# A change to a kernel

A Trainium2 kernel in Tile. Each change is traced through the code before it is run; then its result is given, and at the end why.

## The inputs

From the reference program:

~~~python
D_MODEL = 2048
BATCH = 1
SEQ = 256
DEPTH = 1
EPS = 1e-6
A_HEADS = 16
A_KV_HEADS = 4
A_HEAD_DIM = 64
A_WIDTH = A_HEADS * A_HEAD_DIM
A_KV_WIDTH = A_KV_HEADS * A_HEAD_DIM
WINDOW = 128
BLOCK = 128
ROT_DIM = A_HEAD_DIM // 4
ROPE_THETA = 500000.0
B_HEADS = 8
B_KEY_DIM = 128
B_VAL_DIM = 128
B_KEY_WIDTH = B_HEADS * B_KEY_DIM
B_WIDTH = B_HEADS * B_VAL_DIM
CHUNK = 64
FF_DIM = 5632
PLE_DIM = 256
SPLITS = (A_WIDTH, A_KV_WIDTH, A_KV_WIDTH, B_KEY_WIDTH, B_KEY_WIDTH, B_WIDTH, B_WIDTH, D_MODEL, D_MODEL)
IN_DIM = A_WIDTH + 2 * A_KV_WIDTH + 2 * B_KEY_WIDTH + 2 * B_WIDTH + 2 * D_MODEL
kernel_name = "hybrid_swa_sink_hgrn2_macaron_ple"
_drawn_inputs = setup_inputs
def setup_inputs(seed: int = 0) -> dict:
    key = jax.random.key(seed)
    ks = jax.random.split(key, 24)
    def nrm(k, shape, fan_in):
        return jax.random.normal(k, shape, jnp.float32) * fan_in ** -0.5
    def gain(k, shape):
        return 1.0 + 0.02 * jax.random.normal(k, shape, jnp.float32)
    return {
        "x": jax.random.normal(ks[0], (BATCH, SEQ, D_MODEL), jnp.float32),
        "p": jax.random.normal(ks[1], (DEPTH, BATCH, SEQ, PLE_DIM), jnp.float32),
        "positions": jnp.broadcast_to(jnp.arange(SEQ, dtype=jnp.int32), (BATCH, SEQ)),
        "ffn1_norm": gain(ks[2], (DEPTH, D_MODEL)),
        "ffn1_w_gate": nrm(ks[3], (DEPTH, D_MODEL, FF_DIM), D_MODEL),
        "ffn1_w_up": nrm(ks[4], (DEPTH, D_MODEL, FF_DIM), D_MODEL),
        "ffn1_w_down": nrm(ks[5], (DEPTH, FF_DIM, D_MODEL), FF_DIM),
        "mix_norm": gain(ks[6], (DEPTH, D_MODEL)),
        "w_in": nrm(ks[7], (DEPTH, D_MODEL, IN_DIM), D_MODEL),
        "attn_sinks": 0.5 * jax.random.normal(ks[8], (DEPTH, A_HEADS), jnp.float32),
        "hgrn_lower_bound": 0.1 * jax.random.normal(ks[9], (DEPTH + 1, B_KEY_WIDTH), jnp.float32),
        "hgrn_norm": gain(ks[10], (DEPTH, B_WIDTH)),
        "w_up_a": nrm(ks[11], (DEPTH, A_WIDTH, D_MODEL), A_WIDTH),
        "w_up_b": nrm(ks[12], (DEPTH, B_WIDTH, D_MODEL), B_WIDTH),
        "w_out": nrm(ks[13], (DEPTH, D_MODEL, D_MODEL), D_MODEL),
        "ffn2_norm": gain(ks[14], (DEPTH, D_MODEL)),
        "ffn2_w_gate": nrm(ks[15], (DEPTH, D_MODEL, FF_DIM), D_MODEL),
        "ffn2_w_up": nrm(ks[16], (DEPTH, D_MODEL, FF_DIM), D_MODEL),
        "ffn2_w_down": nrm(ks[17], (DEPTH, FF_DIM, D_MODEL), FF_DIM),
        "ple_norm": gain(ks[18], (DEPTH, D_MODEL)),
        "ple_w_gate": nrm(ks[19], (DEPTH, D_MODEL, D_MODEL), D_MODEL),
        "ple_w_proj": nrm(ks[20], (DEPTH, PLE_DIM, D_MODEL), PLE_DIM),
        "final_norm": gain(ks[21], (D_MODEL,)),
    }
def setup_inputs(seed=0):
    import zlib
    import numpy as np
    out = dict(_drawn_inputs(seed))
    spreads = {}
    factors = {'ffn1_norm': 6.663,
     'mix_norm': 6.206,
     'attn_sinks': 200.0,
     'hgrn_lower_bound': 8.0,
     'hgrn_norm': 24.31,
     'ffn2_norm': 25.191,
     'ple_norm': 200.0,
     'final_norm': 21.088,
     'p': 3.05,
     'ple_w_gate': 13.026,
     'ple_w_proj': 3.04}
    for name, (base, spread) in spreads.items():
        noise = np.random.default_rng([zlib.crc32(name.encode()), seed]).standard_normal(out[name].shape)
        drawn = base * np.exp(spread * noise) if base else spread * noise
        out[name] = __import__('jax').numpy.asarray(drawn.astype(out[name].dtype))
    for name, factor in factors.items():
        out[name] = (out[name] * factor).astype(out[name].dtype)
    return out
~~~

## The kernel

This version passes the check below. Parts that the changes do not touch are left out, as marked.

~~~python
import math
from contextlib import ExitStack
import numpy as np
import concourse.bass as bass
import concourse.tile as tile
from concourse import mybir
from concourse._compat import with_exitstack
F32 = mybir.dt.float32
F32R = mybir.dt.float32r
I32 = mybir.dt.int32
U8 = mybir.dt.uint8
AF = mybir.ActivationFunctionType
ALU = mybir.AluOpType
AX = mybir.AxisListType
P = 128
D = 2048
S = 256
KC = D // P
FF = 5632
EPS = 1e-6
LEVELS = (1, 2, 4, 8, 16, 32, 64)
AHEAD = 4
LEAD = 3
ACTS = 23
PRIO = 3000
class Operands:
    def __init__(self):
        self.plain, self.roles = {}, {}
    def plain_at(self, k):
        return self.plain[k // 4][k // 2 % 2][:, k % 2]
class Weights:
    def __init__(self, tc, pool, order, aps):
        self.tc, self.nc, self.pool = tc, tc.nc, pool
        self.order, self.aps = order, aps
        self.done = 0
        self.loaded = 0
        self.raws = {}
        self.used = 0
        self.ready = {}
        self.delayed = []
        self.queues = [[], []]
    def later(self, n, fn):
        self.delayed.append([n, fn])
    def pump(self):
        for d in self.delayed:
            d[0] -= 1
        due = [d for d in self.delayed if d[0] <= 0]
        self.delayed = [d for d in self.delayed if d[0] > 0]
        for _, fn in due:
            fn()
        for q, width in zip(self.queues, (1, 2)):
            for task in q[:width]:
# ... lines 53 to 56 left out
    def drain(self):
        while self.delayed or any(self.queues):
            self.pump()
    def tile(self, tag, i, bufs, dt=F32R):
        return self.pool.tile([P, 1024], dt, tag=tag, name=f"{tag}{i}", bufs=bufs)
    def load(self, parts=1):
# ... lines 63 to 65 left out
        if key[0] == "S":
            _, first, second, q, role = key
            if role > 3:
                return
            (name, nb), kg = ((first, 2 * q), (first, 2 * q + 1), (second, 2 * q + 1), (second, 2 * q))[role]
            idx = (kg, nb)
        else:
            name, idx = key
        src = self.aps[name]
        for j in idx:
            src = src[j]
        with self.tc.high_priority(offset=PRIO if i > 12 else 0):
            raw = self.raws[i] = self.tile("raw", i, 8, F32)
            n = 1024 // parts
            for p in range(parts):
                c = slice(p * n, (p + 1) * n)
                self.nc.sync.dma_start(raw[:, c], src[:, c])
    def prep(self, parts=1):
        nc = self.nc
        i = self.done
        self.done += 1
        while self.loaded < min(i + 1 + (LEAD if i > 12 else 0), len(self.order)):
            self.load(parts)
        key = self.order[i]
        add = lambda out, a, b: nc.vector.tensor_tensor(out, a, b, op=ALU.add)
        with self.tc.high_priority(offset=PRIO if i > 12 else 0):
            role = key[-1] if key[0] == "S" else 0
            raws = [self.raws.get(i - role + k) for k in range(4)]
            src = raws[(0, 1, 2, 0, 2, 3, 1)[role]]
            if role == 3:
                b11, b21, b22, b12 = raws
                add(b22, b12, b22)
                add(b12, b11, b12)
                add(b11, b11, b22)
            elif role == 6:
                add(raws[1], raws[1], raws[0])
            hi, lo = self.tile("whi", i, 5), self.tile("wlo", i, 5)
            n = 1024 // parts
            for p in range(parts):
                c = slice(p * n, (p + 1) * n)
                nc.scalar.copy(hi[:, c], src[:, c])
                nc.vector.tensor_tensor(lo[:, c], src[:, c], hi[:, c].bitcast(F32), op=ALU.subtract)
        if key[0] != "S":
            del self.raws[i]
        elif role == 6:
            for k in range(4):
                del self.raws[i - 6 + k]
        self.ready[i] = (hi, lo)
    def next(self, key):
        i = self.used
        assert self.order[i] == key, (self.order[i], key)
        self.used += 1
        while self.done < min(i + 1 + AHEAD, len(self.order)):
            self.prep()
        self.pump()
        return self.ready.pop(i)
FF_SLICES = (((0, 3), (0, 2)), ((3, 5), (2, 4)), ((5, 7), (4, 6)), ((7, 9), (6, 8)), ((9, 11), (8, 11)))
PATTERN = "PSPS"
PAIRS = ("w_i", "w_og", "w_qa")
MIX = (("fq", 0), ("kv", 0), ("fq", 1), ("fq", 2), ("fq", 3))
GATES = ((0, 1), (), (2,), (3,))
LATE = (3, 3, 3, 2)
def weight_order():
    order = []
    def add(name, *idx):
        order.append((name, tuple(idx)))
    def block(name, nb, kg1=8, kg0=0):
        for kg in range(kg0, kg1):
            add(name, kg, nb)
    def ffn(n):
        for (a, b), (da, db) in FF_SLICES:
            for c in range(a, b):
                g, u = f"ffn{n}_gate", f"ffn{n}_up"
                if n == 1 and c == 0:
                    block(g, c)
                    block(u, c)
                    continue
                for q, kind in enumerate(PATTERN):
                    if kind == "S":
                        order.extend(("S", (g, c), (u, c), q, role) for role in range(7))
                    else:
                        order.extend((v, (2 * q + k, c)) for k in range(2) for v in (g, u))
            for nb in range(4):
                block(f"ffn{n}_down", nb, 2 * db, 2 * da)
    def pair(first, second):
        for q, kind in enumerate(PATTERN):
            if kind == "S":
                order.extend(("S", first, second, q, role) for role in range(7))
            else:
                order.extend((name, (2 * q + k, nb)) for k in range(2) for name, nb in (first, second))
    ffn(1)
    for name in PAIRS:
        pair((name, 0), (name, 1))
    for what, j in MIX:
        if what == "fq":
            for h in (2 * j, 2 * j + 1):
                for w in ("w_f", "w_q"):
                    for hh in range(2):
                        add(w, h, hh)
        else:
            block("w_kv", j)
    for nb in range(4):
        for g in GATES[nb]:
            block("w_ga", g)
            block("w_gb", g)
        block("w_ua", nb, 4)
        block("w_ub", nb, 4)
    for nb in (0, 2):
        pair(("w_out", nb), ("w_out", nb + 1))
    ffn(2)
    block("ple_proj", 0, 1)
    block("ple_proj", 1, 1)
    pair(("ple_gate", 0), ("ple_gate", 1))
    for nb in (2, 3):
        block("ple_proj", nb, 1)
        block("ple_gate", nb)
    return order
@with_exitstack
def decoder_layer(ctx: ExitStack, tc: tile.TileContext, io, out):
    nc = tc.nc
    const = ctx.enter_context(tc.tile_pool(name="const", bufs=1))
    sb = ctx.enter_context(tc.tile_pool(name="sb", bufs=1))
    psum = ctx.enter_context(tc.tile_pool(name="psum", bufs=1, space=bass.MemoryType.PSUM))
    def acc(name):
        return psum.tile([P, 512], F32, tag="acc", name=name, bufs=4)
    def misc(shape, name):
        return psum.tile(shape, F32, tag="misc", name=name, bufs=4)
    counter = [0]
    def uid(s):
        counter[0] += 1
        return f"{s}_{counter[0]}"
    def atile(shape=(P, 2, 2, S), dt=F32R, name="act"):
        return sb.tile(list(shape), dt, tag="act", name=uid(name), bufs=ACTS)
    def etile(shape=(P, 512), name="e"):
        return sb.tile(list(shape), F32, tag="e", name=uid(name), bufs=4)
    def gtile(shape=(P, 2, S), name="g"):
        return sb.tile(list(shape), F32, tag="g", name=uid(name), bufs=3)
    ident = const.tile([P, P], F32, name="ident")
    vecs = const.tile([P, 72], F32, name="vecs")
    ones = const.tile([P, P], F32, name="ones")
    nhalf = const.tile([P, 4], F32, name="nhalf")
    nc.gpsimd.memset(nhalf, -0.5)
    nc.gpsimd.memset(ones, 1.0)
    warm = const.tile([P, 4], F32, name="warm")
    nc.scalar.activation(warm, nhalf, AF.Silu)
    nc.scalar.dma_start(vecs, io["vecs"])
    gains = {n: vecs[:, i * KC:(i + 1) * KC] for i, n in enumerate(("ffn1", "mix", "ffn2", "ple"))}
    hgain = vecs[:, 64:72]
    x = [[sb.tile([P, 512], F32, tag=f"x{t}{nb}", name=f"x{t}{nb}") for nb in range(4)] for t in range(2)]
    W = Weights(tc, sb, weight_order(), io)
    def new_hT(stage):
        return [atile(name=f"hT{stage}") for _ in range(8)]
    def split_scaled(dst, src, g, vector=False):
        if vector:
            nc.vector.tensor_scalar(dst[:, 0], src, g, None, op0=ALU.mult)
        else:
            nc.scalar.activation(dst[:, 0], src, AF.Copy, scale=g)
        nc.vector.scalar_tensor_tensor(dst[:, 1], src, g, dst[:, 0].bitcast(F32), op0=ALU.mult, op1=ALU.subtract)
    def square_sum(ss, src):
        junk = etile([P, 512], name="junk")
        nc.scalar.activation(junk[:, 0:src.shape[1]], src, AF.Square, accum_out=ss)
    def inv_rms(ss, stage):
        r = const.tile([P, ss.shape[1]], F32, name=f"rstd{stage}")
        nc.vector.tensor_reduce(r, ss, axis=AX.X, op=ALU.add)
        nc.vector.tensor_scalar(r, r, 1.0 / D, EPS, op0=ALU.mult, op1=ALU.add)
        nc.gpsimd.tensor_tensor(r, r, nhalf[:, 0:ss.shape[1]], op=ALU.pow)
        return r
    def broadcast_cols(r, stage):
        dg = gtile([P, 2, P], name="dg")
        ps = misc([P, S], uid("rb"))
        for t in range(2):
            nc.vector.tensor_scalar(dg[:, t], ident, r[:, t:t + 1], None, op0=ALU.mult)
            nc.tensor.matmul(ps[:, t * P:(t + 1) * P], ones, dg[:, t], start=True, stop=True)
        rB = sb.tile([P, S], F32, tag="rB", name=f"rB{stage}", bufs=1)
        nc.scalar.copy(rB, ps)
        return rB
    def block_a(name, nb, stat, kgs=8, kg0=0, bank=acc):
        ps = [bank(uid("pa")) for _ in range(2)]
        for j in range(kgs):
            parts = [v.rearrange("p (c n) -> p c n", c=2) for v in W.next((name, (kg0 + j, nb)))]
            mm_a(ps, parts, stat, j, (0, 1), j == kgs - 1)
        return ps
    def mm_a(ps, parts, stat, j, ts, last, cols=slice(0, 512)):
        hi, lo = (v[:, :, cols] for v in parts)
        for c in range(2):
            ks = stat(2 * j + c)
            for t in ts:
                tok = slice(t * P, (t + 1) * P)
                nc.tensor.matmul(ps[t], ks[:, 0, tok], hi[:, c], start=(j == 0 and c == 0), stop=False)
                nc.tensor.matmul(ps[t], ks[:, 1, tok], hi[:, c], start=False, stop=False)
        for c in range(2):
            ks = stat(2 * j + c)
            for t in ts:
                tok = slice(t * P, (t + 1) * P)
                nc.tensor.matmul(ps[t], ks[:, 0, tok], lo[:, c], start=False, stop=(last and c == 1))
    def chunk_b(name, f, mov, halves=2):
        ps = acc(uid("pb"))
        for j in range(halves):
            hi, lo = W.next((name, (f, j)))
            hi, lo = (v.rearrange("p (c n) -> p c n", c=8) for v in (hi, lo))
            for c0 in (0, 4):
                k = 8 * j + c0
                mm_b(ps, hi[:, c0:c0 + 4], lo[:, c0:c0 + 4], lambda c: mov(k + c), k == 0, k + 4 == 8 * halves)
        return ps
    def mm_b(ps, hi, lo, mov, first, last):
        for c in range(4 - last):
            nc.tensor.matmul(ps, hi[:, c], mov(c), start=(first and c == 0), stop=False)
        for c in range(4):
            nc.tensor.matmul(ps[:, 0:S], lo[:, c], mov(c)[:, 0], start=False, stop=False)
        if last:
            nc.tensor.matmul(ps, hi[:, 3], mov(3), start=False, stop=True)
    def evac_b(dst, ps, rB=None):
        nc.scalar.copy(dst, ps[:, S:2 * S])
        nc.vector.tensor_tensor(dst, ps[:, 0:S], dst, op=ALU.add)
        if rB is not None:
            nc.vector.tensor_tensor(dst, dst, rB, op=ALU.mult)
    def split(dst, src):
        nc.scalar.copy(dst[:, 0], src)
        nc.vector.tensor_tensor(dst[:, 1], src, dst[:, 0].bitcast(F32), op=ALU.subtract)
    def transpose_split(dst, srcs, kp):
        pt = misc([P, 2, S], uid("tp"))
        for c in range(2):
            for t in range(2):
                i = 2 * kp + c
                nc.tensor.transpose(pt[:, c, t * P:(t + 1) * P], srcs[t][:, i * P:(i + 1) * P], ident)
        with tc.high_priority(offset=PRIO + 1000):
            nc.scalar.copy(dst[:, :, 0], pt)
            nc.vector.tensor_tensor(dst[:, :, 1], pt, dst[:, :, 0].bitcast(F32), op=ALU.subtract)
    def transposed(srcs, kp, name):
        pt = misc([P, 2, S], uid(name))
        for c in range(2):
            for t in range(2):
                i = 2 * kp + c
                nc.tensor.transpose(pt[:, c, t * P:(t + 1) * P], srcs[t][:, i * P:(i + 1) * P], ident)
        return pt
    def scaled_parts(A, q, s, gain, kind):
        xs = [etile(name="xs") for _ in range(2)]
        for t in range(2):
            nc.scalar.activation(xs[t], x[t][q], AF.Copy, scale=s[:, t:t + 1])
        A.plain[q] = [atile(name="ap") for _ in range(2)]
        if kind == "S":
            full = [atile([P, 4, 2, P], F32, name="af") for _ in range(2)]
            quarter = full[0].rearrange("p (k c) t n -> p k c t n", k=2)
        for kp in range(2):
            pt = transposed(xs, kp, "tx")
            for c in range(2):
                f = 4 * q + 2 * kp + c
                if kind == "P":
                    split_scaled(A.plain[q][kp][:, c], pt[:, c], gain[:, f:f + 1])
                else:
                    nc.scalar.activation(quarter[:, kp, c], pt[:, c].rearrange("p (t n) -> p t n", t=2), AF.Copy, scale=gain[:, f:f + 1])
            if kind == "S":
                v = quarter[:, kp].rearrange("p c t n -> p c (t n)")
                dst = A.plain[q][kp]
                nc.scalar.copy(dst[:, :, 0], v)
                nc.vector.tensor_tensor(dst[:, :, 1], v, dst[:, :, 0].bitcast(F32), op=ALU.subtract)
        if kind == "P":
            return
        A.roles[q] = sum_parts(A, q, quarter, full[1])
    def role_parts(A, q):
        full, sums = (atile([P, 4, 2, P], F32, name="af") for _ in range(2))
        quarter = full.rearrange("p (k c) t n -> p k c t n", k=2)
        for kp in range(2):
            v = A.plain[q][kp].bitcast(F32)
            nc.vector.tensor_tensor(quarter[:, kp].rearrange("p c t n -> p c (t n)"), v[:, :, 0], v[:, :, 1], op=ALU.add)
        A.roles[q] = sum_parts(A, q, quarter, sums)
    def sum_parts(A, q, quarter, sums):
# ... lines 333 to 339 left out
        raw = lambda k, t: lambda c: tuple(A.plain[q][k][:, c, h, t * P:(t + 1) * P] for h in range(2))
        mix = lambda i: lambda c: (hi[:, i, c], lo[:, i, c])
        return (raw(0, 0), raw(1, 0), mix(3), mix(1), mix(2), mix(0), raw(1, 1))
    def strassen_group(first, second, A, pattern, post):
        banks = {}
        done = {}
        P1, P2, Q3, Q6, Q7, Q5, P4, PE_ = range(8)
        def bank(i):
            if i not in banks:
                banks[i] = (acc if i < 4 else misc)(*((uid("ps"),) if i < 4 else ([P, 512], uid("ps"))))
            return banks[i]
        def todo(i):
            return 6 * pattern.count("S") * (i < 7) + 12 * pattern.count("P") * (i in (P2, Q3, P4, PE_))
        def mm(i, stat, mov):
            done[i] = done.get(i, 0) + 1
            nc.tensor.matmul(bank(i), stat, mov, start=done[i] == 1, stop=done[i] == todo(i))
        def tt(out, b, other, op=ALU.add):
            nc.vector.tensor_tensor(out, banks[b], other, op=op)
        def evict():
            while steps and all(done.get(b) == todo(b) for b in steps[0][0]):
                steps.pop(0)[1]()
        g, u, tmp = (atile([P, 2, 512], F32, name="ff") for _ in range(3))
        p1, v2 = tmp[:, 0], tmp[:, 1]
        steps = {
            "p1": ((P1,), lambda: nc.scalar.copy(p1, banks[P1])),
            "g0": ((P1, P2), lambda: (tt(g[:, 0], P2, p1), post(g, 0, 0))),
            "v2": ((P1, Q6), lambda: tt(v2, Q6, p1, ALU.subtract)),
            "v3": ((Q6, Q7), lambda: tt(g[:, 1], Q7, v2)),
            "w": ((Q6, Q5), lambda: tt(u[:, 0], Q5, v2)),
            "v4": ((Q7, Q5), lambda: tt(u[:, 1], Q5, g[:, 1])),
            "g1": ((P4, Q5), lambda: (tt(g[:, 1], P4, g[:, 1], ALU.subtract), post(g, 1, 0))),
            "u0": ((Q3, Q5), lambda: (tt(u[:, 0], Q3, u[:, 0]), post(u, 0, 1))),
            "u1": ((PE_, Q5), lambda: (tt(u[:, 1], PE_, u[:, 1]), post(u, 1, 1))),
        }
        by_end = "p1 g0 v2 v3 w v4 u0 u1 g1" if pattern[-1] == "S" else "p1 v2 v3 w v4 g0 g1 u0 u1"
        steps = [steps[k] for k in by_end.split()]
        for q, kind in enumerate(pattern):
            if kind == "S":
                for role in range(7):
                    hi, lo = (v.rearrange("p (c n) -> p c n", c=2) for v in W.next(("S", first, second, q, role)))
                    for c in range(2):
                        sh, sl = A.roles[q][role](c)
                        mm(role, sh, hi[:, c])
                        mm(role, sl, hi[:, c])
                    for c in range(2):
                        mm(role, A.roles[q][role](c)[0], lo[:, c])
                    evict()
            else:
                for k in range(2):
                    for (name, nb), (b0, b1) in ((first, (P2, P4)), (second, (Q3, PE_))):
                        hi, lo = (v.rearrange("p (c n) -> p c n", c=2) for v in W.next((name, (2 * q + k, nb))))
                        for c in range(2):
                            for t, b in enumerate((b0, b1)):
                                tok = slice(t * P, (t + 1) * P)
                                mm(b, A.plain[q][k][:, c, 0, tok], hi[:, c])
                                mm(b, A.plain[q][k][:, c, 1, tok], hi[:, c])
                        for c in range(2):
                            for t, b in enumerate((b0, b1)):
                                mm(b, A.plain[q][k][:, c, 0, t * P:(t + 1) * P], lo[:, c])
                        evict()
        assert not steps
        return g, u
    def ffn(n, A, hT, r_of, on_block):
        stat = lambda k: hT[k // 2][:, k % 2]
        acts, es = {}, {}
        def to_act(c, kp):
            acts[2 * c + kp] = at = atile()
            transpose_split(at, [es[c][:, t] for t in range(2)], kp)
        def between(c, b):
            if c + 1 < b:
                acts.update({2 * c: None, 2 * c + 1: None})
                for kp in range(2):
                    W.later(3 + kp, lambda kp=kp: to_act(c, kp))
        for (a, b), (da, db) in FF_SLICES:
            for c in range(a, b):
                gate, up = f"ffn{n}_gate", f"ffn{n}_up"
                if n == 1 and c == 0:
                    pg = block_a(gate, c, stat)
                    e = es[c] = atile([P, 2, 512], F32, name="ff")
                    for t in range(2):
                        nc.scalar.copy(e[:, t], pg[t])
                    pu = block_a(up, c, stat)
                    r = r_of()
                    for t in range(2):
                        nc.scalar.activation(e[:, t], e[:, t], AF.Silu, scale=r[:, t:t + 1])
                        nc.vector.scalar_tensor_tensor(e[:, t], pu[t], r[:, t:t + 1], e[:, t], op0=ALU.mult, op1=ALU.mult)
                    between(c, b)
                    continue
                def silu(g, t, second):
                    if second:
                        return
                    nc.scalar.activation(g[:, t], g[:, t], AF.Silu, scale=1.0 if n == 1 else r_of()[:, t:t + 1])
                e, u = strassen_group((gate, c), (up, c), A, PATTERN, silu)
                for t in range(2):
                    if n == 1:
                        nc.vector.tensor_tensor(e[:, t], u[:, t], e[:, t], op=ALU.mult)
                    else:
                        nc.vector.scalar_tensor_tensor(e[:, t], u[:, t], r_of()[:, t:t + 1], e[:, t], op0=ALU.mult, op1=ALU.mult)
                es[c] = e
                between(c, b)
            late = []
            for c in range(da, b):
                for kp in range(2):
                    if 2 * c + kp in acts:
                        continue
                    late.append(lambda c=c, kp=kp: to_act(c, kp))
            for i, fn in enumerate(late):
                if i < 2:
                    fn()
                else:
                    W.later(i - 1, fn)
            for nb in range(4):
                ps = block_a(f"ffn{n}_down", nb, lambda k: acts[k // 2 + 2 * da][:, k % 2], 2 * (db - da), 2 * da)
                for t in range(2):
                    nc.vector.scalar_tensor_tensor(x[t][nb], ps[t], 0.5, x[t][nb], op0=ALU.mult, op1=ALU.add)
                if db == 11:
                    on_block(nb)
    def scaled_stage(stage, gain, first=3):
        ss = const.tile([P, 2, 4], F32, name=f"ss{stage}")
        s3 = const.tile([P, 2], F32, name=f"s3{stage}")
        v3 = const.tile([P, 2], F32, name=f"v3{stage}")
        A, left = Operands(), []
        def on_block(nb):
            for t in range(2):
                square_sum(ss[:, t, nb:nb + 1], x[t][nb])
            if nb == first - 1:
                nc.vector.tensor_reduce(v3, ss[:, :, 0:first], axis=AX.X, op=ALU.add)
                nc.vector.tensor_scalar(v3, v3, 1.0 / (512 * first), EPS, op0=ALU.mult, op1=ALU.add)
                nc.gpsimd.tensor_tensor(s3, v3, nhalf[:, 0:2], op=ALU.pow)
                nc.vector.tensor_tensor(v3, v3, s3, op=ALU.mult)
                for q in range(first):
                    W.later(1 + 2 * q, lambda q=q: scaled_parts(A, q, s3, gain, PATTERN[q]))
            if nb == 3:
                r = inv_rms(ss, stage)
                nc.vector.tensor_tensor(r, r, v3, op=ALU.mult)
                left.append(r)
                for q in range(first, 4):
                    W.later(q - 1, lambda q=q: scaled_parts(A, q, s3, gain, PATTERN[q]))
        return A, on_block, left
    hT = new_hT("f1")
    ss = const.tile([P, 2, 4], F32, name="ssf1")
    def load_xt(i):
        xt = gtile(name="xt")
        nc.sync.dma_start(xt, io["xT"][:, 2 * i:2 * i + 2, :])
        for c in range(2):
            k = 2 * i + c
            split_scaled(hT[k // 2][:, k % 2], xt[:, c], gains["ffn1"][:, k:k + 1], vector=(c == 1 and i < 3))
    def load_in_order(dst, src):
        tc.keep_in_program_order(nc.sync.dma_start(dst, src))
    load_xt(0)
    W.prep(parts=2)
    load_xt(1)
    for i in range(2, 5):
        W.prep()
        load_xt(i)
    for i in range(5, 8):
        W.later(i - 4, lambda i=i: load_xt(i))
    def load_x(t, nb):
        load_in_order(x[t][nb], io["x"][t, nb])
        square_sum(ss[:, t, nb:nb + 1], x[t][nb])
    load_in_order(ident, io["ident"])
    for nb in range(4):
        for t in range(2):
            W.later(2 + nb, lambda t=t, nb=nb: load_x(t, nb))
    first = []
    def r_first():
        if not first:
            first.append(inv_rms(ss, "f1"))
        return first[0]
    lmask = const.tile([P, 8, 64], U8, name="lmask")
    pmask = const.tile([P, P], U8, name="pmask")
    cpT = const.tile([P, 2, P], F32, name="cpT")
    sink = const.tile([P, 16], F32, name="sink")
    neg = const.tile([P, 1], F32, name="neg")
    hlb = const.tile([P, 8, 2], F32, name="hlb")
    pos = const.tile([P, 2], I32, name="pos")
    freq = const.tile([P, 8], F32, name="freq")
    lb = const.tile([P, 8], F32, name="lb")
    omlb = const.tile([P, 8], F32, name="omlb")
    cs = const.tile([P, 2, 2, 16], F32, name="cs")
    wides = []
    def load_mix_constants():
        for t_, n_ in ((cpT, "cpT"), (sink, "sink"), (hlb, "hlb"), (pos, "pos"), (freq, "freq")):
            load_in_order(t_, io[n_])
        nc.gpsimd.memset(neg, -3.0e38)
        wides.append(atile([P, 640], I32, name="wide"))
        load_in_order(wides[0], io["masks"])
    def mix_constants():
        nc.vector.tensor_copy(lmask.rearrange("p a s -> p (a s)"), wides[0][:, 0:512])
        nc.vector.tensor_copy(pmask, wides[0][:, 512:640])
        lmx = const.tile([P, 8], F32, name="lmx")
# ... lines 531 to 537 left out
        ang = const.tile([P, 2, 8], F32, name="ang")
        rnd = const.tile([P, 2, 8], F32, name="rnd")
        big = const.tile([P, 2, 8], F32, name="big")
        part = const.tile([P, 2, 8], F32, name="part")
        posf = const.tile([P, 2], F32, name="posf")
# ... lines 543 to 546 left out
        pieces = []
        rest = two_pi
        for _ in range(5):
# ... lines 550 to 554 left out
        magic = 12582912.0
        def turns(dst, src, mul):
            nc.vector.tensor_scalar(dst, src, 1.0 / (two_pi * mul), magic, op0=ALU.mult, op1=ALU.add)
            nc.vector.tensor_scalar(dst, dst, -magic, None, op0=ALU.add)
        def less(a, src, n, mul, i):
            nc.vector.scalar_tensor_tensor(a, n, -pieces[i] * mul, src, op0=ALU.mult, op1=ALU.add)
        turns(big, ang, 4096.0)
# ... lines 562 to 579 left out
    mA, on_block, mrs = scaled_stage("mx", gains["mix"])
# ... lines 581 to 584 left out
    mr = mrs[0]
    rB = []
    W.later(4, lambda: rB.append(broadcast_cols(mr, "mx")))
    mov_h = mA.plain_at
    def nat(ps, func=AF.Copy):
        d = atile([P, 2, 512], F32, name="nat")
        for t in range(2):
            nc.scalar.activation(d[:, t], ps[t], func, scale=mr[:, t:t + 1])
        return d
    out_b = [None] * 4
    out_a = [None] * 4
    def rope(q, t, heads):
        v = q.rearrange("p (h d) -> p h d", d=64)[:, 0:heads, 0:16]
        tmp = gtile([P, 2, 8, 16], name="rope")
        for i in range(2):
            nc.vector.tensor_tensor(tmp[:, i, 0:heads], v, cs[:, t, i].unsqueeze(1).to_broadcast([P, heads, 16]), op=ALU.mult)
        nc.vector.tensor_tensor(v[:, :, 0:8], tmp[:, 0, 0:heads, 0:8], tmp[:, 1, 0:heads, 8:16], op=ALU.subtract)
        nc.vector.tensor_tensor(v[:, :, 8:16], tmp[:, 0, 0:heads, 8:16], tmp[:, 1, 0:heads, 0:8], op=ALU.add)
    kvn = []
    kT = []
    def kv_block(ps):
        kds = []
        both = nat(ps)
        for t in range(2):
            n = both[:, t]
            kvn.append(n)
            rope(n, t, 4)
            kd = etile([P, 4, 2, 64], name="kd")
            nc.vector.tensor_copy(kd, n[:, 0:256].rearrange("p (h d) -> p h d", d=64).unsqueeze(2).to_broadcast([P, 4, 2, 64]))
            kds.append(kd)
        yield
        yield
        k2 = atile(dt=F32, name="kT")
        kT.extend(k2[:, i] for i in range(2))
        for t in range(2):
            pt = misc([P, 4, P], uid("kt"))
            for g in range(4):
                nc.tensor.transpose(pt[:, g], kds[t][:, g].rearrange("p a d -> p (a d)"), ident)
            for i in range(2):
                nc.scalar.copy(kT[i][:, :, t * P:(t + 1) * P], pt[:, 2 * i:2 * i + 2])
            yield
    def q_block(both, j):
        ns = [both[:, t] for t in range(2)]
        for t in range(2):
            rope(ns[t], t, 8)
        yield
        yield
        q2 = atile(dt=F32, name="qT")
        qT = [q2[:, i] for i in range(2)]
        for t in range(2):
            pt = misc([P, 4, P], uid("qt"))
            for i in range(4):
                nc.tensor.transpose(pt[:, i], ns[t][:, i * P:(i + 1) * P], ident)
            for i in range(2):
                nc.scalar.copy(qT[i][:, :, t * P:(t + 1) * P], pt[:, 2 * i:2 * i + 2])
            yield
        for i in range(2):
            for t in range(2):
                W.queues[1].append(attend(qT[i], 2 * j + i, t))
    def attend(qT, g, t):
# ... lines 645 to 660 left out
        st = sb.tile([P, 4, 4], F32, tag="stat", name=uid("st"), bufs=4)
        snk = sink[:, 4 * g:4 * g + 4]
        mx, sm, es = st[:, 0], st[:, 1], st[:, 2]
        nc.vector.tensor_reduce(mx, s, axis=AX.X, op=ALU.max)
# ... lines 665 to 700 left out
    def hgrn_scores(z, j):
# ... lines 702 to 706 left out
        nc.scalar.activation(zf, zf, AF.Sigmoid, scale=-1.0)
# ... lines 708 to 714 left out
        sc = sb.tile([P, 4, 64], F32, tag="sc", name=uid("sc"), bufs=2)
        sT = zs[:, 1].rearrange("p a (b c) -> p (a b) c", c=P)
        sX = sb.tile([P, 2, P], F32, tag="sX", name=uid("sX"), bufs=4)
# ... lines 718 to 749 left out
        for a in range(2):
            c = slice(a * 64, a * 64 + 64)
            nc.scalar.copy(sT[c, :, c], sc[c])
        ps = misc([P, 2, P], uid("lx"))
        for i in range(2):
            c = i * S
            nc.tensor.matmul(ps[:, i], k[:, c:c + P], q[:, c + P:c + S], start=True, stop=True)
        nc.scalar.copy(sX, ps)
    def hgrn_out(j):
        sT, sX = sTs.pop(j)
        po = misc([P, 4, P], uid("ho"))
        nb = j // 2
        col = [slice(((2 * j + i) % 4) * P, ((2 * j + i) % 4) * P + P) for i in range(2)]
        for i in range(2):
            nc.tensor.matmul(po[:, 2 * i], sT[:, 2 * i], vb[nb][:, 0, col[i]], start=True, stop=True)
            nc.tensor.matmul(po[:, 2 * i + 1], sT[:, 2 * i + 1], vb[nb][:, 1, col[i]], start=True, stop=False)
            nc.tensor.matmul(po[:, 2 * i + 1], sX[:, i], vb[nb][:, 0, col[i]], start=False, stop=True)
        o = etile([P, 4, P], name="ho")
        ss = sb.tile([P, 4], F32, tag="hss", name=uid("hss"), bufs=2)
        for i in range(4):
            nc.scalar.activation(o[:, i], po[:, i], AF.Square, accum_out=ss[:, i:i + 1])
        nc.vector.tensor_scalar(ss, ss, 1.0 / P, EPS, op0=ALU.mult, op1=ALU.add)
        nc.gpsimd.tensor_tensor(ss, ss, nhalf, op=ALU.pow)
        for i in range(4):
            nc.vector.scalar_tensor_tensor(o[:, i], po[:, i], ss[:, i:i + 1], og[nb][:, i % 2, col[i // 2]], op0=ALU.mult, op1=ALU.mult)
        yield
        yield
        yield
        pt = misc([P, 2, S], uid("hp"))
        for i in range(4):
            nc.tensor.transpose(pt[:, i // 2, (i % 2) * P:(i % 2) * P + P], o[:, i], ident)
        out_b[j] = atile(name="ob")
        for i in range(2):
            h = 2 * j + i
            split_scaled(out_b[j][:, i], pt[:, i], hgain[:, h:h + 1])
    pairs = {}
    for name in PAIRS:
        def post(d, t, second, func=AF.Silu if name == "w_og" else AF.Copy):
            nc.scalar.activation(d[:, t], d[:, t], func, scale=mr[:, t:t + 1])
        pairs[name] = strassen_group((name, 0), (name, 1), mA, PATTERN, post)
    vb, og = pairs["w_i"], pairs["w_og"]
    mA.roles.clear()
    for what, j in MIX:
        if what == "fq":
            z = atile(dt=F32, name="z")
            for i in range(2):
                pf = chunk_b("w_f", 2 * j + i, mov_h)
                pq = chunk_b("w_q", 2 * j + i, mov_h)
                evac_b(z[:, 0, i], pf, rB[0])
                evac_b(z[:, 1, i], pq, rB[0])
            W.queues[0].extend((hgrn_scores(z, j), hgrn_out(j)))
        else:
            W.queues[1].append(kv_block(block_a("w_kv", j, mov_h)))
            W.queues[1].extend(q_block(pairs["w_qa"][i], i) for i in range(2))
    mO = Operands()
    sga, sgb = {}, {}
    A2, on_block, left2 = scaled_stage("f2", gains["ffn2"], 2)
    for nb in range(4):
        for g in GATES[nb]:
            sga[g] = nat(block_a("w_ga", g, mov_h), AF.Sigmoid)
            sgb[g] = nat(block_a("w_gb", g, mov_h), AF.Sigmoid)
        if nb == 0:
            W.drain()
        a, b = sga.pop(nb), sgb.pop(nb)
        e = [etile(name="mg") for _ in range(2)]
        pa = block_a("w_ua", nb, lambda k: out_a[k // 2][:, k % 2], 4)
        for t in range(2):
            nc.vector.tensor_tensor(e[t], pa[t], a[:, t], op=ALU.mult)
        pb = block_a("w_ub", nb, lambda k: out_b[k // 2][:, k % 2], 4)
        for t in range(2):
            nc.vector.tensor_tensor(b[:, t], pb[t], b[:, t], op=ALU.mult)
            nc.vector.tensor_tensor(e[t], e[t], b[:, t], op=ALU.add)
        mO.plain[nb] = [atile(name="mT") for _ in range(2)]
        for kp in range(2):
            W.later(LATE[nb] + kp, lambda nb=nb, e=e, kp=kp: transpose_split(mO.plain[nb][kp], e, kp))
        if PATTERN[nb] == "S":
            W.later(LATE[nb] + 2, lambda nb=nb: role_parts(mO, nb))
    for nb in (0, 2):
        def merged(d, t, second, nb=nb):
            nc.vector.tensor_tensor(x[t][nb + second], d[:, t], x[t][nb + second], op=ALU.add)
        strassen_group(("w_out", nb), ("w_out", nb + 1), mO, PATTERN, merged)
        on_block(nb)
        on_block(nb + 1)
    pA, on_block, prs = scaled_stage("pl", gains["ple"])
    ffn(2, A2, None, lambda: left2[0], on_block)
    praw = gtile(name="praw")
    nc.scalar.dma_start(praw, io["pT"])
    pT = atile(name="pT")
    for c in range(2):
        split(pT[:, c], praw[:, c])
    fn = []
    for i in range(2):
        f_ = atile([P, 2, 512], F32, name="fn")
        for c in range(2):
            nc.scalar.dma_start(f_[:, c], io["fn"][:, (2 * i + c) * 512:(2 * i + c + 1) * 512])
            fn.append(f_[:, c])
    ss = const.tile([P, 2, 5], F32, name="ssend")
    hstat = pA.plain_at
    def gate_add(t, nb, pg, pp, c):
        sg = gtile([P, 512], name="sgp")
        nc.scalar.activation(sg[:, c], pg, AF.Sigmoid, scale=pr[:, t:t + 1])
        nc.vector.tensor_tensor(sg[:, c], pp, sg[:, c], op=ALU.mult)
        nc.vector.tensor_tensor(x[t][nb][:, c], sg[:, c], x[t][nb][:, c], op=ALU.add)
    pr = prs[0]
    proj = []
    for nb in range(2):
        pp = block_a("ple_proj", nb, lambda k: pT[:, k], kgs=1, bank=lambda n: misc([P, 512], n))
        proj.append(atile([P, 2, 512], F32, name="pp"))
        for t in range(2):
            nc.scalar.copy(proj[nb][:, t], pp[t])
    def gated(d, t, nb):
        nc.scalar.activation(d[:, t], d[:, t], AF.Sigmoid, scale=pr[:, t:t + 1])
        nc.vector.tensor_tensor(d[:, t], proj[nb][:, t], d[:, t], op=ALU.mult)
        nc.vector.tensor_tensor(x[t][nb], d[:, t], x[t][nb], op=ALU.add)
        square_sum(ss[:, t, nb:nb + 1], x[t][nb])
        nc.vector.tensor_tensor(x[t][nb], x[t][nb], fn[nb], op=ALU.mult)
    strassen_group(("ple_gate", 0), ("ple_gate", 1), pA, PATTERN, gated)
    for nb in range(2, 3):
        pp = block_a("ple_proj", nb, lambda k: pT[:, k], kgs=1, bank=lambda n: misc([P, 512], n))
        pg = block_a("ple_gate", nb, hstat)
        for t in range(2):
            gate_add(t, nb, pg[t], pp[t], slice(0, 512))
            square_sum(ss[:, t, nb:nb + 1], x[t][nb])
            nc.vector.tensor_tensor(x[t][nb], x[t][nb], fn[nb], op=ALU.mult)
    pp = block_a("ple_proj", 3, lambda k: pT[:, k], kgs=1, bank=lambda n: misc([P, 512], n))
    quads = [[(acc(uid("pa")) if t == 0 else misc([P, 512], uid("pa")))[:, 0:256] for _ in range(2)] for t in range(2)]
    halves = [slice(0, 256), slice(256, 512)]
    pieces = []
    for j in range(8):
        hi, lo = W.next(("ple_gate", (j, 3)))
        pieces.append([v.rearrange("p (c n) -> p c n", c=2) for v in (hi, lo)])
        if j < 4:
            for c in range(2):
                mm_a([quads[t][c] for t in range(2)], pieces[j], hstat, j, (0, 1), False, halves[c])
    for t in range(2):
        for c, cols in enumerate(halves):
            for j in range(4, 8):
                mm_a([q[c] for q in quads], pieces[j], hstat, j, (t,), j == 7, cols)
            with tc.high_priority(offset=2000):
                gate_add(t, 3, quads[t][c], pp[t][:, cols], cols)
        for c, cols in enumerate(halves):
            square_sum(ss[:, t, 3 + c:4 + c], x[t][3][:, cols])
            nc.vector.tensor_tensor(x[t][3][:, cols], x[t][3][:, cols], fn[3][:, cols], op=ALU.mult)
        r = inv_rms(ss[:, t:t + 1], f"end{t}")
        for nb in range(4):
            rows = out[t * P:(t + 1) * P, nb * 512:(nb + 1) * 512]
            if nb % 2 == 0:
                nc.vector.tensor_scalar(x[t][nb], x[t][nb], r[:, 0:1], None, op0=ALU.mult)
            else:
                nc.scalar.activation(x[t][nb], x[t][nb], AF.Copy, scale=r[:, 0:1])
            nc.sync.dma_start(rows, x[t][nb])
def _pack_a(w):
    k, n = w.shape
    return w.reshape(k // 256, 2, P, n // 512, 512).transpose(0, 3, 2, 1, 4).reshape(k // 256, n // 512, P, 1024)
def _pack_b(w):
    k, f = w.shape
    return w.reshape(k // 1024, 8, P, f // P, P).transpose(3, 0, 2, 1, 4).reshape(f // P, k // 1024, P, 1024)
def _masks():
    i = np.arange(P)
    s, t = i[:, None] % 64, i[None, 0:64]
    lm = [s == t]
    for l in LEVELS:
        lm.append((s // (2 * l) == t // (2 * l)) & (s % (2 * l) < l) & (t % (2 * l) >= l))
    lm = np.concatenate(lm + [i[None, :] > i[:, None]], axis=1).astype(np.int32)
    cp = np.stack([i[:, None] <= i[None, :], i[:, None] > i[None, :]], 1).astype(np.float32)
    return lm, cp
def _layout(a):
# ... lines 917 to 919 left out
    d["x"] = x.reshape(2, P, 4, 512).transpose(0, 2, 1, 3)
    d["xT"] = x.T.reshape(KC, P, S).transpose(1, 0, 2)
    d["pT"] = a["p"][0, 0].T.reshape(2, P, S).transpose(1, 0, 2)
    d["pos"] = a["positions"][0].reshape(2, P).T
    cols = [a[n][0].reshape(KC, P).T for n in ("ffn1_norm", "mix_norm", "ffn2_norm", "ple_norm")]
    d["vecs"] = np.concatenate(cols + [a["hgrn_norm"][0].reshape(8, P).T], axis=1)
    for n in (1, 2):
        for part in ("gate", "up", "down"):
            d[f"ffn{n}_{part}"] = _pack_a(a[f"ffn{n}_w_{part}"][0])
    w = a["w_in"][0]
# ... lines 930 to 934 left out
    d["w_og"] = _pack_a(w[:, 4608:5632])
    d["w_ga"] = _pack_a(w[:, 5632:7680])
    d["w_gb"] = _pack_a(w[:, 7680:9728])
    d["w_ua"] = _pack_a(a["w_up_a"][0])
    d["w_ub"] = _pack_a(a["w_up_b"][0])
# ... lines 940 to 951 left out
def kernel(**inputs):
# ... lines 953 to 955 left out
    arrays, io = {}, {}
    for name, arr in _layout(inputs).items():
        arrays[f"in_{name}"] = arr
        io[name] = nc.dram_tensor(f"in_{name}", arr.shape, mybir.dt.from_np(arr.dtype), kind="ExternalInput").ap()
    out = nc.dram_tensor("out_0", (S, D), F32, kind="ExternalOutput").ap()
# ... lines 961 to 965 left out
~~~

## The check

Each version is built for the chip and then run in the instruction-level simulator with its race detector on. The run must end, and the outputs must be finite and agree with the reference within bounds. A version can fail by a data race, a semaphore race, a deadlock, NaN or inf, wrong values, a read of memory that it has not written, or a refusal by the build. The simulator fills memory that was never written with NaN and refuses most reads of bytes that still belong to an earlier tile. Tile gives a tile its slot at its first write; tiles of one tag take their slots in the order in which the code first writes them, while other ready work may be reordered; a deadlock over slots is found when the kernel is built.

## Change 1, to the kernel above

~~~diff
--- before.py
+++ after.py
@@ -21,7 +21,7 @@
 LEVELS = (1, 2, 4, 8, 16, 32, 64)
 AHEAD = 4
 LEAD = 3
-ACTS = 23
+ACTS = 27
 PRIO = 3000
 class Operands:
     def __init__(self):
@@ -79,7 +79,9 @@
             n = 1024 // parts
             for p in range(parts):
                 c = slice(p * n, (p + 1) * n)
-                self.nc.sync.dma_start(raw[:, c], src[:, c])
+                dma = self.nc.sync.dma_start(raw[:, c], src[:, c])
+                if i < 2:
+                    self.tc.keep_in_program_order(dma)
     def prep(self, parts=1):
         nc = self.nc
         i = self.done
@@ -123,8 +125,7 @@
 PATTERN = "PSPS"
 PAIRS = ("w_i", "w_og", "w_qa")
 MIX = (("fq", 0), ("kv", 0), ("fq", 1), ("fq", 2), ("fq", 3))
-GATES = ((0, 1), (), (2,), (3,))
-LATE = (3, 3, 3, 2)
+GATES = ((0,), (1,), (2,), (3,))
 def weight_order():
     order = []
     def add(name, *idx):
@@ -166,12 +167,15 @@
             block("w_kv", j)
     for nb in range(4):
         for g in GATES[nb]:
-            block("w_ga", g)
-            block("w_gb", g)
+            if g < 1:
+                block("w_ga", g)
+                block("w_gb", g)
+            else:
+                pair(("w_ga", g), ("w_gb", g))
         block("w_ua", nb, 4)
         block("w_ub", nb, 4)
-    for nb in (0, 2):
-        pair(("w_out", nb), ("w_out", nb + 1))
+    for nb in range(4):
+        block("w_out", nb)
     ffn(2)
     block("ple_proj", 0, 1)
     block("ple_proj", 1, 1)
@@ -211,7 +215,17 @@
     nc.scalar.dma_start(vecs, io["vecs"])
     gains = {n: vecs[:, i * KC:(i + 1) * KC] for i, n in enumerate(("ffn1", "mix", "ffn2", "ple"))}
     hgain = vecs[:, 64:72]
-    x = [[sb.tile([P, 512], F32, tag=f"x{t}{nb}", name=f"x{t}{nb}") for nb in range(4)] for t in range(2)]
+    dram = ctx.enter_context(tc.tile_pool(name="dram", bufs=1, space=bass.MemoryType.DRAM))
+    xa = [atile([P, 2, 512], F32, name="x") for _ in range(4)]
+    xd = [dram.tile([P, 2, 512], F32, name=f"xd{nb}") for nb in range(4)]
+    x = [[xa[nb][:, t] for nb in range(4)] for t in range(2)]
+    def x_out(nb):
+        nc.sync.dma_start(xd[nb], xa[nb])
+    def x_in(nb):
+        xa[nb] = atile([P, 2, 512], F32, name="x")
+        nc.sync.dma_start(xa[nb], xd[nb])
+        for t in range(2):
+            x[t][nb] = xa[nb][:, t]
     W = Weights(tc, sb, weight_order(), io)
     def new_hT(stage):
         return [atile(name=f"hT{stage}") for _ in range(8)]
@@ -454,7 +468,7 @@
                     nc.vector.scalar_tensor_tensor(x[t][nb], ps[t], 0.5, x[t][nb], op0=ALU.mult, op1=ALU.add)
                 if db == 11:
                     on_block(nb)
-    def scaled_stage(stage, gain, first=3):
+    def scaled_stage(stage, gain):
         ss = const.tile([P, 2, 4], F32, name=f"ss{stage}")
         s3 = const.tile([P, 2], F32, name=f"s3{stage}")
         v3 = const.tile([P, 2], F32, name=f"v3{stage}")
@@ -462,25 +476,26 @@
         def on_block(nb):
             for t in range(2):
                 square_sum(ss[:, t, nb:nb + 1], x[t][nb])
-            if nb == first - 1:
-                nc.vector.tensor_reduce(v3, ss[:, :, 0:first], axis=AX.X, op=ALU.add)
-                nc.vector.tensor_scalar(v3, v3, 1.0 / (512 * first), EPS, op0=ALU.mult, op1=ALU.add)
+            if nb == 2:
+                nc.vector.tensor_reduce(v3, ss[:, :, 0:3], axis=AX.X, op=ALU.add)
+                nc.vector.tensor_scalar(v3, v3, 1.0 / 1536, EPS, op0=ALU.mult, op1=ALU.add)
                 nc.gpsimd.tensor_tensor(s3, v3, nhalf[:, 0:2], op=ALU.pow)
                 nc.vector.tensor_tensor(v3, v3, s3, op=ALU.mult)
-                for q in range(first):
+                for q in range(3):
                     W.later(1 + 2 * q, lambda q=q: scaled_parts(A, q, s3, gain, PATTERN[q]))
             if nb == 3:
                 r = inv_rms(ss, stage)
                 nc.vector.tensor_tensor(r, r, v3, op=ALU.mult)
                 left.append(r)
-                for q in range(first, 4):
-                    W.later(q - 1, lambda q=q: scaled_parts(A, q, s3, gain, PATTERN[q]))
+                W.later(2, lambda: scaled_parts(A, 3, s3, gain, PATTERN[3]))
         return A, on_block, left
     hT = new_hT("f1")
     ss = const.tile([P, 2, 4], F32, name="ssf1")
     def load_xt(i):
         xt = gtile(name="xt")
-        nc.sync.dma_start(xt, io["xT"][:, 2 * i:2 * i + 2, :])
+        dma = nc.sync.dma_start(xt, io["xT"][:, 2 * i:2 * i + 2, :])
+        if i < 3:
+            tc.keep_in_program_order(dma)
         for c in range(2):
             k = 2 * i + c
             split_scaled(hT[k // 2][:, k % 2], xt[:, c], gains["ffn1"][:, k:k + 1], vector=(c == 1 and i < 3))
@@ -788,7 +803,8 @@
             nc.scalar.activation(d[:, t], d[:, t], func, scale=mr[:, t:t + 1])
         pairs[name] = strassen_group((name, 0), (name, 1), mA, PATTERN, post)
     vb, og = pairs["w_i"], pairs["w_og"]
-    mA.roles.clear()
+    for nb in range(4):
+        W.later(2 + nb, lambda nb=nb: x_out(nb))
     for what, j in MIX:
         if what == "fq":
             z = atile(dt=F32, name="z")
@@ -801,15 +817,23 @@
         else:
             W.queues[1].append(kv_block(block_a("w_kv", j, mov_h)))
             W.queues[1].extend(q_block(pairs["w_qa"][i], i) for i in range(2))
-    mO = Operands()
+    mT = {}
     sga, sgb = {}, {}
-    A2, on_block, left2 = scaled_stage("f2", gains["ffn2"], 2)
+    A2, on_block, left2 = scaled_stage("f2", gains["ffn2"])
     for nb in range(4):
         for g in GATES[nb]:
-            sga[g] = nat(block_a("w_ga", g, mov_h), AF.Sigmoid)
-            sgb[g] = nat(block_a("w_gb", g, mov_h), AF.Sigmoid)
+            if g < 1:
+                sga[g] = nat(block_a("w_ga", g, mov_h), AF.Sigmoid)
+                sgb[g] = nat(block_a("w_gb", g, mov_h), AF.Sigmoid)
+                continue
+            def gate(d, t, second):
+                nc.scalar.activation(d[:, t], d[:, t], AF.Sigmoid, scale=mr[:, t:t + 1])
+            sga[g], sgb[g] = strassen_group(("w_ga", g), ("w_gb", g), mA, PATTERN, gate)
         if nb == 0:
             W.drain()
+        if nb == 3:
+            for b in range(4):
+                W.later(2 + b, lambda b=b: x_in(b))
         a, b = sga.pop(nb), sgb.pop(nb)
         e = [etile(name="mg") for _ in range(2)]
         pa = block_a("w_ua", nb, lambda k: out_a[k // 2][:, k % 2], 4)
@@ -819,17 +843,14 @@
         for t in range(2):
             nc.vector.tensor_tensor(b[:, t], pb[t], b[:, t], op=ALU.mult)
             nc.vector.tensor_tensor(e[t], e[t], b[:, t], op=ALU.add)
-        mO.plain[nb] = [atile(name="mT") for _ in range(2)]
         for kp in range(2):
-            W.later(LATE[nb] + kp, lambda nb=nb, e=e, kp=kp: transpose_split(mO.plain[nb][kp], e, kp))
-        if PATTERN[nb] == "S":
-            W.later(LATE[nb] + 2, lambda nb=nb: role_parts(mO, nb))
-    for nb in (0, 2):
-        def merged(d, t, second, nb=nb):
-            nc.vector.tensor_tensor(x[t][nb + second], d[:, t], x[t][nb + second], op=ALU.add)
-        strassen_group(("w_out", nb), ("w_out", nb + 1), mO, PATTERN, merged)
+            mT[2 * nb + kp] = m = atile(name="mT")
+            W.later(3 + kp, lambda m=m, e=e, kp=kp: transpose_split(m, e, kp))
+    for nb in range(4):
+        ps = block_a("w_out", nb, lambda k: mT[k // 2][:, k % 2])
+        for t in range(2):
+            nc.vector.tensor_tensor(x[t][nb], ps[t], x[t][nb], op=ALU.add)
         on_block(nb)
-        on_block(nb + 1)
     pA, on_block, prs = scaled_stage("pl", gains["ple"])
     ffn(2, A2, None, lambda: left2[0], on_block)
     praw = gtile(name="praw")
@@ -872,32 +893,42 @@
             square_sum(ss[:, t, nb:nb + 1], x[t][nb])
             nc.vector.tensor_tensor(x[t][nb], x[t][nb], fn[nb], op=ALU.mult)
     pp = block_a("ple_proj", 3, lambda k: pT[:, k], kgs=1, bank=lambda n: misc([P, 512], n))
-    quads = [[(acc(uid("pa")) if t == 0 else misc([P, 512], uid("pa")))[:, 0:256] for _ in range(2)] for t in range(2)]
     halves = [slice(0, 256), slice(256, 512)]
+    whole = acc(uid("pa"))
+    parts1 = [(acc if c == 0 else misc)(*((uid("pa"),) if c == 0 else ([P, 512], uid("pa"))))[:, 0:256] for c in range(2)]
     pieces = []
     for j in range(8):
         hi, lo = W.next(("ple_gate", (j, 3)))
         pieces.append([v.rearrange("p (c n) -> p c n", c=2) for v in (hi, lo)])
         if j < 4:
+            mm_a([whole], pieces[j], hstat, j, (0,), False)
             for c in range(2):
-                mm_a([quads[t][c] for t in range(2)], pieces[j], hstat, j, (0, 1), False, halves[c])
-    for t in range(2):
-        for c, cols in enumerate(halves):
-            for j in range(4, 8):
-                mm_a([q[c] for q in quads], pieces[j], hstat, j, (t,), j == 7, cols)
-            with tc.high_priority(offset=2000):
-                gate_add(t, 3, quads[t][c], pp[t][:, cols], cols)
-        for c, cols in enumerate(halves):
-            square_sum(ss[:, t, 3 + c:4 + c], x[t][3][:, cols])
-            nc.vector.tensor_tensor(x[t][3][:, cols], x[t][3][:, cols], fn[3][:, cols], op=ALU.mult)
+                mm_a([None, parts1[c]], pieces[j], hstat, j, (1,), False, halves[c])
+    def finish(t, pg, cols, i):
+        with tc.high_priority(offset=2000):
+            gate_add(t, 3, pg, pp[t][:, cols], cols)
+            square_sum(ss[:, t, 3 + i:4 + i], x[t][3][:, cols])
+            nc.vector.tensor_tensor(y[t][:, cols], x[t][3][:, cols], fn[3][:, cols], op=ALU.mult)
+    def rows_out(t):
         r = inv_rms(ss[:, t:t + 1], f"end{t}")
-        for nb in range(4):
-            rows = out[t * P:(t + 1) * P, nb * 512:(nb + 1) * 512]
-            if nb % 2 == 0:
-                nc.vector.tensor_scalar(x[t][nb], x[t][nb], r[:, 0:1], None, op0=ALU.mult)
+        for nb, src in enumerate((x[t][0], x[t][1], x[t][2], y[t])):
+            if nb < 3:
+                nc.vector.tensor_scalar(src, src, r[:, 0:1], None, op0=ALU.mult)
             else:
-                nc.scalar.activation(x[t][nb], x[t][nb], AF.Copy, scale=r[:, 0:1])
-            nc.sync.dma_start(rows, x[t][nb])
+                nc.scalar.activation(src, src, AF.Copy, scale=r[:, 0:1])
+        for nb, src, queue in ((0, x[t][0], nc.sync), (1, x[t][1], nc.sync), (3, y[t], nc.scalar), (2, x[t][2], nc.scalar)):
+            queue.dma_start(out[t * P:(t + 1) * P, nb * 512:(nb + 1) * 512], src)
+    y = [etile(name="y") for _ in range(2)]
+    nc.vector.memset(ss[:, 0, 4:5], 0.0)
+    for j in range(4, 8):
+        mm_a([whole], pieces[j], hstat, j, (0,), j == 7)
+    finish(0, whole, slice(0, 512), 0)
+    rows_out(0)
+    for c in range(2):
+        for j in range(4, 8):
+            mm_a([None, parts1[c]], pieces[j], hstat, j, (1,), j == 7, halves[c])
+        finish(1, parts1[c], halves[c], c)
+    rows_out(1)
 def _pack_a(w):
     k, n = w.shape
     return w.reshape(k // 256, 2, P, n // 512, 512).transpose(0, 3, 2, 1, 4).reshape(k // 256, n // 512, P, 1024)
~~~

### Trace

1. The hunks, in order.
 - `ACTS` 23→27: slots of tag "act", 4096 bytes per partition each.
 - `load`: `keep_in_program_order` on the raw DMAs for i<2.
 - `GATES` one per nb; `LATE` removed.
 - `weight_order`: gates 1..3 become `pair(w_ga, w_gb)`; `w_out` becomes plain blocks.
 - `x`: eight own-tag tiles become halves of four "act" tiles `xa`; DRAM tiles `xd`; `x_out`, `x_in`.
 - `scaled_stage`: `first` fixed at 3. `load_xt`: program order for i<3.
 - `mA.roles.clear()` gone; `x_out` queued before MIX.
 - Gates 1..3 through `strassen_group`; `x_in` queued at nb==3.
 - `mO` becomes `mT`; `w_out` through `block_a`.
 - Tail: banks `whole` and `parts1`, tiles `y`, `finish`, `rows_out`, output DMAs on two queues.

2. Space. Eight x tiles of 512×4 = 2048 bytes took 16384 bytes. Four more act slots of 4096 take 16384. SBUF does not grow. `xd` is in DRAM.

3. Early DMAs. The ordered chain is xt0, raw0 in two parts, xt1, raw1, xt2, then ident and the rest. Could a member wait for a later one? xt0..xt2 take the three "g" slots and raw0, raw1 two of eight raw slots, so none of them waits for a slot. `load` assigns `dma` before its use. This closes.

4. Weight order against consumption. For nb=0: w_ga 0, w_gb 0 (8 each), w_ua 4, w_ub 4; the loop calls four `block_a` in that order. For nb=1: `pair(("w_ga",1),("w_gb",1))`, then ua, ub. `strassen_group(("w_ga", g), ("w_gb", g), ...)` asks `(name, (2*q+k, nb))` with first before second in P, and `("S", first, second, q, role)` in S, which is what `pair` emits. `block("w_out", nb)` emits (kg, nb), and `block_a` asks (j, nb). The assert in `next` holds.

5. Roles. Gates 1..3 read `mA.roles[1]` and `[3]`, and the clear that would have emptied them is gone. `gate` scales by `mr`, as `post` does for PAIRS. In `steps`, `post(g,0,0)` touches g[:,0], which no later step reads; g[:,1] is used as v3/v4 before its post, and u[:,0] likewise. The sigmoid is therefore applied only to finished values. `sga, sgb` are [P,2,512], like `nat`'s output.

6. Lifetime of x. Are there readers between `x_out` and `x_in`? The mix-stage `scaled_parts` for q=3 is due two pumps after ffn1, inside the first pair. `x_out(nb)` fires at MIX pumps 2..5. The f2 `on_block` runs only after `w_out`. At nb==3 `x_in(b)` is due at pumps 2..5; w_ua and w_ub give 8 pumps, so all four rebindings precede `tensor_tensor(x[t][nb], ps[t], x[t][nb])`. `x` is the list that every closure indexes late, so the new halves are seen. Each `xd[nb]` is written once and then read; it is a pool tile, so the dependency between the two DMAs is tracked and becomes a completion wait. The Trainium skill says two DMAs on one queue are not ordered except by that semaphore.

7. Act slots: does 27 suffice? mA holds 8 plain tiles. `mix(i)` reads hi[:, i, c] and lo[:, i, c], 4·2·128 floats, one act tile each: 4 role tiles over q=1,3. The allocation lines in `sum_parts` are left out; only hi and lo are read afterwards.
 - End of PAIRS: 12 + x 4 + six pair tiles + tmp = 23.
 - MIX: the first z is written after four pumps, when three `x_out` have been issued: 12+6+1 plus x remnants. With x gone, 27−12 = 15 slots stay for the rest; before it was 23−8 = 15. Hidden lines of `attend` and `hgrn_scores` are unchanged and get the same room.
 - nb=0: gate 0 holds two nat tiles beside 12, leaving 13; before, four beside 8 of 23 left 11.
 - nb=1, gate 1: 12 + out_a 4 + out_b 4 + mT 2 + g,u,tmp 3 = 25.
 - nb=2, gate 2: 12 + 8 + mT 4 + 3 = 27, exactly full.
 - nb=3, gate 3: mT[4], mT[5] come at pumps 3 and 4, giving 12+8+6 = 26; g,u,tmp are first written at q=3, when plain[0..2] and roles[1] have had their last matmul (8 freed): 18+3 = 21.

8. Is the full point at nb=2 a cycle? The three writes need slots held earlier by gate 1's g, u, tmp. Their last readers are the merge `tensor_tensor` lines of nb=1 and earlier steps, all ahead in program order. No later instruction is needed, so it closes with no slot spare.

9. Slots after that. At `x_in`: out 8, mT 6, a,b 2, at most 4 mA remnants = 20, plus x 4 = 24. mT[6], mT[7] follow at `w_out` pumps 3 and 4, when a and b, out_a, out_b are done. w_out block 3: mT 8 + x 4 + q0's 2 + q1's 6 = 20, then q2's 2. ffn2 has 27−4 = 23 beside x, the old number.

10. mT read before write? `block_a("w_out", 0)` reads mT[j] at trip j. mT[6] is written at j=2 and mT[7] at j=3. Reads come at j=6 and 7. mT[4], mT[5] were written in gate 3.

11. PSUM in the gates. A strassen group takes four acc and four misc banks. The pending transposes of the previous nb fire at the third and fourth next, both inside q=0, when only P4 and PE_ hold misc. Two `pt` fill the other two and are evacuated by ACT and DVE instructions independent of the group; Q7 and Q5 then get them. `W.drain()` at nb==0 emptied the queues, so no task wants misc inside gates 1..3. The e pairs (tag "e", 4) are released there too.

12. A2 with first=3. v3 divides by 1536 = 512·3 over `ss[:, :, 0:3]`. q0..q2 are due at pumps 1, 3, 5 of block 3 (8 pumps); q3 at pump 2 of ffn2's first group, ahead of q=3. Its x sources are already updated.

13. Tail. pp takes two misc, `parts1[1]` a third; `whole` and `parts1[0]` take two acc. Each accumulation has a bank of its own, so no `first_mm` clears another group's bits; the PSUM page gives the clear as the whole 2 KiB bank. `mm_a([whole],...,(0,))` starts at j=0,c=0 and stops at j=7. `[None, parts1[c]]` with ts=(1,) never touches None. Pieces 4..7 are re-read for t=1: four live whi tiles of five, and the order has ended, so no later weight tile needs their slots.

14. Values in the tail. ss[:,0,4] is set by the memset, ss[:,0,3] by `finish(0, ..., 0)`; ss[:,1,3:5] by both halves. `inv_rms` reads five written columns. y[0] is written over 512 columns, y[1] in two halves, before `rows_out`. `y` is bound before `finish` is called. Tag "e": two y plus rotating junk fits four. x[t][0..2] already hold fn's product. Four DMAs per t write the four column blocks once; SP and ACT may both issue plain DMAs.

15. Weighing. Nothing was found that breaks order, space or initialisation. The riskiest new access is the x spill with its reload, closed by the eight pumps of w_ua and w_ub before `w_out` reads x and by the tracked `xd` tiles. Next is the exactly full act tag in gate 2, closed by nb=1's merges preceding it. The forecast is a pass.

Verdict before the run: it passes the check (chance of passing: 82 in 100).

### Result

The version passed the check.

## Why change 1 passed

A near version deadlocked:

~~~text
DeadlockException: Deadlock detected!
Tile ff_542_9840 (needed by I-10125, InstTensorTensor from kernel.py::370) is waiting for a slot of tag 'act' of pool 'sb' (bufs=27); all of that tag's slots are held by ap_269_5770, ap_270_5771, ap_275_5830, ap_276_5831, ap_285_5900, ap_286_5901, ap_298_5992, ap_299_5993, as_281_5856, as_282_5857, as_304_6018, as_305_6019, as_553_9944, as_554_9945, ff_544_9842, mT_530_9666, mT_531_9667, mT_540_9838, mT_541_9839, oa_378_7671, oa_404_7926, oa_430_8233, oa_456_8498, ob_385_7746, ob_455_8493, ob_498_9046, ob_522_9490.
[cut]
~~~

From that version to this one (the hunks that bear on the fault; 9 others are left out):

~~~diff
--- before.py
+++ after.py
@@ -124,6 +126,5 @@
 PAIRS = ("w_i", "w_og", "w_qa")
 MIX = (("fq", 0), ("kv", 0), ("fq", 1), ("fq", 2), ("fq", 3))
-GATES = ((0, 1), (), (2,), (3,))
-LATE = (3, 3, 3, 2)
+GATES = ((0,), (1,), (2,), (3,))
 def weight_order():
     order = []
@@ -174,6 +175,6 @@
         block("w_ua", nb, 4)
         block("w_ub", nb, 4)
-    for nb in (0, 2):
-        pair(("w_out", nb), ("w_out", nb + 1))
+    for nb in range(4):
+        block("w_out", nb)
     ffn(2)
     block("ple_proj", 0, 1)
@@ -816,10 +818,10 @@
             W.queues[1].append(kv_block(block_a("w_kv", j, mov_h)))
             W.queues[1].extend(q_block(pairs["w_qa"][i], i) for i in range(2))
-    mO = Operands()
+    mT = {}
     sga, sgb = {}, {}
-    A2, on_block, left2 = scaled_stage("f2", gains["ffn2"], 2)
+    A2, on_block, left2 = scaled_stage("f2", gains["ffn2"])
     for nb in range(4):
         for g in GATES[nb]:
-            if g < 2:
+            if g < 1:
                 sga[g] = nat(block_a("w_ga", g, mov_h), AF.Sigmoid)
                 sgb[g] = nat(block_a("w_gb", g, mov_h), AF.Sigmoid)
@@ -842,15 +844,12 @@
             nc.vector.tensor_tensor(b[:, t], pb[t], b[:, t], op=ALU.mult)
             nc.vector.tensor_tensor(e[t], e[t], b[:, t], op=ALU.add)
-        mO.plain[nb] = [atile(name="mT") for _ in range(2)]
         for kp in range(2):
-            W.later(LATE[nb] + kp, lambda nb=nb, e=e, kp=kp: transpose_split(mO.plain[nb][kp], e, kp))
-        if PATTERN[nb] == "S":
-            W.later(LATE[nb] + 2, lambda nb=nb: role_parts(mO, nb))
-    for nb in (0, 2):
-        def merged(d, t, second, nb=nb):
-            nc.vector.tensor_tensor(x[t][nb + second], d[:, t], x[t][nb + second], op=ALU.add)
-        strassen_group(("w_out", nb), ("w_out", nb + 1), mO, PATTERN, merged)
+            mT[2 * nb + kp] = m = atile(name="mT")
+            W.later(3 + kp, lambda m=m, e=e, kp=kp: transpose_split(m, e, kp))
+    for nb in range(4):
+        ps = block_a("w_out", nb, lambda k: mT[k // 2][:, k % 2])
+        for t in range(2):
+            nc.vector.tensor_tensor(x[t][nb], ps[t], x[t][nb], op=ALU.add)
         on_block(nb)
-        on_block(nb + 1)
     pA, on_block, prs = scaled_stage("pl", gains["ple"])
     ffn(2, A2, None, lambda: left2[0], on_block)
~~~

The tightest place is tag "act" in gate 2 (nb=2). Held there are 8 plain and 4 role tiles of `mA`, because gate 3 still reads them, then 4 `oa`, 4 `ob` and 4 `mT`: 24 of 27. The group's g, u and tmp make exactly 27. What keeps it there is the plain merge path, `mT[2 * nb + kp] = m = atile(name="mT")`, with `block_a("w_out", ...)` afterwards: nothing else is stored per merge block.

The near version still had `W.later(LATE[nb] + 2, lambda nb=nb: role_parts(mO, nb))`. `LATE[1]` is 3, so for nb=1 this fires at the fifth pump of gate 2, long before the group's results at q=3.

Its message counts 8 ap, 4 as, 4 oa, 4 ob, 4 mT, two more as (`as_553`, `as_554`) and `ff_544`: 27. By allocation order `ff_544` is likely tmp and `ff_542` g. g finds no slot. The `mA` tiles wait for gate 3, oa and ob for the coming `w_ua` and `w_ub`, mT and the new as tiles for `w_out`, tmp for the group's own later steps; all come after g.

The rule, as the check above states it: same-tag tiles take slots at their first writes, in the order in which the code writes them.

On a chip. No chip run of this version is shown, and a pass in the simulator leaves that open.

The trace in hindsight. The forecast was right. Step 7 decided it: "12 + 8 + mT 4 + 3 = 27, exactly full" recounts correctly, and the near run's list shows the same 24 held tiles plus two extra role sums and tmp. Step 8 supplies the closing reason, that gate 1's tiles are released by merges earlier in code. 

Step 7 rested on the left-out `sum_parts` keeping only two tiles per S quarter; the message supports this, with four as tiles for `mA` and no af tile held. Its equal-room argument for the mix stage rested on the left-out `attend` and `hgrn_scores`. The pass settles that doubt, and those about `x_in`, the misc banks and the tail, for the simulator only.

To carry over. When a change keeps operand tiles alive across further matmul groups of one tag, count every holder at each group's first output write; two stored sums per block can turn an exactly full tag into a build-time deadlock.
